# A change to a kernel

A Trainium2 kernel in Tile for eight cores. Each change is traced through the code before it is run; then its result is given, and at the end why.

## The inputs

From the reference program:

~~~python
D_MODEL = 1024
BATCH = 1
SEQ = 512
DEPTH = 1
MIX_WIDTH = D_MODEL
HEAD_DIM = 64
A_WIDTH = D_MODEL // 4
B_WIDTH = D_MODEL // 2
C_WIDTH = D_MODEL // 4
A_HEADS = A_WIDTH // HEAD_DIM
B_HEADS = B_WIDTH // HEAD_DIM
C_GROUPS = C_WIDTH // HEAD_DIM
IN_COLS = 2 * A_WIDTH + 3 * B_WIDTH + 2 * C_WIDTH
CHUNK = 128
MOBA_BLOCK = 256
MOBA_TOPK = 3
Q_BLK = 64
CONV_WIDTH = 31
MEM_LEN = 256
X_HEADS = 4
X_HEAD_DIM = D_MODEL // X_HEADS
D_FF = 4 * D_MODEL
EPS = 1e-6
kernel_name = "hymba_style_gmlp_moba_conformer_hybrid"
_drawn_inputs = setup_float32
def setup_float32(seed: int = 0) -> dict:
    key = jax.random.key(0)
    ks = jax.random.split(key, 24)
    f32 = jnp.float32
    L = DEPTH
    def nrm(k, shape, scale):
        return jax.random.normal(k, shape, f32) * scale
    def gain(k, shape):
        return 1.0 + 0.05 * jax.random.normal(k, shape, f32)
    return {
        "x": nrm(ks[0], (BATCH, SEQ, D_MODEL), 1.0),
        "mem": nrm(ks[1], (BATCH, MEM_LEN, D_MODEL), 1.0),
        "pre_mix_g": gain(ks[2], (L, D_MODEL)),
        "w_in": nrm(ks[3], (L, D_MODEL, IN_COLS), D_MODEL ** -0.5),
        "gate_ln_g": gain(ks[4], (L, A_WIDTH)),
        "gate_ln_b": nrm(ks[5], (L, A_WIDTH), 0.02),
        "w_s": nrm(ks[6], (L, A_HEADS, CHUNK, CHUNK), CHUNK ** -0.5),
        "b_s": nrm(ks[7], (L, A_HEADS, CHUNK), 0.02),
        "w_dw": nrm(ks[8], (L, CONV_WIDTH, C_WIDTH), CONV_WIDTH ** -0.5),
        "b_dw": nrm(ks[9], (L, C_WIDTH), 0.02),
        "conv_gn_g": gain(ks[10], (L, C_WIDTH)),
        "conv_gn_b": nrm(ks[11], (L, C_WIDTH), 0.02),
        "w_out": nrm(ks[12], (L, MIX_WIDTH, D_MODEL), MIX_WIDTH ** -0.5),
        "post_mix_g": gain(ks[13], (L, D_MODEL)),
        "pre_x_g": gain(ks[14], (L, D_MODEL)),
        "mem_g": gain(ks[15], (L, D_MODEL)),
        "w_xq": nrm(ks[16], (L, D_MODEL, D_MODEL), D_MODEL ** -0.5),
        "w_xkv": nrm(ks[17], (L, D_MODEL, 2 * D_MODEL), D_MODEL ** -0.5),
        "w_xo": nrm(ks[18], (L, D_MODEL, D_MODEL), D_MODEL ** -0.5),
        "post_x_g": gain(ks[19], (L, D_MODEL)),
        "pre_ffn_g": gain(ks[20], (L, D_MODEL)),
        "w_ff1": nrm(ks[21], (L, D_MODEL, D_FF), D_MODEL ** -0.5),
        "w_ff2": nrm(ks[22], (L, D_FF, D_MODEL), D_FF ** -0.5),
        "post_ffn_g": gain(ks[23], (L, D_MODEL)),
    }
def setup_float32(seed=0):
    import zlib
    import numpy as np
    out = dict(_drawn_inputs(seed))
    spreads = {}
    factors = {'gate_ln_g': 3.277, 'gate_ln_b': 6.839, 'b_s': 5.301, 'b_dw': 2.715, 'conv_gn_b': 5.599}
    for name, (base, spread) in spreads.items():
        noise = np.random.default_rng([zlib.crc32(name.encode()), seed]).standard_normal(out[name].shape)
        drawn = base * np.exp(spread * noise) if base else spread * noise
        out[name] = __import__('jax').numpy.asarray(drawn.astype(out[name].dtype))
    for name, factor in factors.items():
        out[name] = (out[name] * factor).astype(out[name].dtype)
    return out
def setup_inputs():
    return {k: jnp.asarray(v).astype(jnp.bfloat16) for k, v in setup_float32(0).items()}
~~~

## The kernel

This version passes the check below. Parts that the changes do not touch are left out, as marked.

~~~python
import numpy as np
import ml_dtypes
from concourse import bass, mybir
AXES = ("core_a", "core_b", "hbm")
G8 = [list(range(8))]
NEG = -1.0e30
EPS = 1e-6
def input_shard_spec():
    return {
        "w_ff1": (None, None, AXES),
        "w_ff2": (None, AXES, None),
    }
def _consts():
    bf = ml_dtypes.bfloat16
    i = np.arange(128)
    eye = np.eye(128)
    mask_q = np.where(i[None, :] <= i[:, None], 0.0, NEG)
    mask_k = np.where(i[:, None] <= i[None, :], 0.0, NEG)
    ones = np.ones((128, 128))
    mean = np.full((128, 128), 2.0 ** -10)
    blk64 = (i[:, None] // 64 == i[None, :] // 64) / 64.0
    blk8 = (i[:, None] // 8 == i[None, :] // 8) / 1024.0
    tril = (i[:, None] <= i[None, :]).astype(np.float64)
    sel = np.zeros((128, 128))
    for m in range(128):
        sel[48 + m % 8, m] = 1.0
    sele = np.zeros((128, 128))
    for m in range(16):
        sele[2 * m, m] = 0.5
    for m in range(3):
        sele[32 + m, 16 + m] = 1.0
    ca = np.concatenate([eye, ones], axis=1).astype(bf)
    cb = np.concatenate([mask_q, mask_k, mean, eye - blk64, blk64, blk8, tril, sel], axis=1).astype(bf)
    kaug = np.zeros((8, 64, 512))
    perm = np.zeros((8, 128, 128))
    t = np.arange(512)
    for h in range(8):
        slope8 = 8.0 * 2.0 ** -(h + 1)
        kaug[h, 0] = slope8 * 256 * (t // 256)
        kaug[h, 1] = slope8 * (t % 256)
        par = h % 2
        for m in range(64):
            src = m if par == 0 else (m + 32) % 64
            for u in range(2):
                for v in range(2):
                    perm[h, 64 * u + src, 64 * v + m] = 1.0
    qaug = np.zeros((64, 512))
    qaug[0:2] = 1.0
    return ca, cb, kaug.astype(bf), perm.astype(bf), qaug.astype(bf), sele[:, 0:32].astype(bf)
def kernel(tc, ins, outs):
    nc = tc.nc
    bf = mybir.dt.bfloat16
    f32 = mybir.dt.float32
    AL = mybir.AluOpType
    AF = mybir.ActivationFunctionType
    ET = mybir.EngineType
    X = mybir.AxisListType.X
    V, S, T, P, Y = nc.vector, nc.scalar, nc.tensor, nc.gpsimd, nc.sync
    ds = bass.ds
    ca_np, cb_np, kaug_np, perm_np, qaug_np, sele_np = _consts()
    c_ca = nc.inline_tensor(ca_np, name="c_ca")
    c_cb = nc.inline_tensor(cb_np, name="c_cb")
    c_kaug = nc.inline_tensor(kaug_np, name="c_kaug")
    c_perm = nc.inline_tensor(perm_np, name="c_perm")
    c_qaug = nc.inline_tensor(qaug_np, name="c_qaug")
    c_sele = nc.inline_tensor(sele_np, name="c_sele")
    x_d = ins["x"][0]
    w_in = ins["w_in"][0].rearrange("(k p) c -> p k c", p=128)
    def gate(later, earlier):
        tc.add_manual_dep(later.ins, earlier.ins.name,
                          mybir.DependencyInfo(mybir.DependencyClass.Sync, mybir.DependencyReason.DATA), reason="load order")
    with tc.sbuf_pool(name="sb", bufs=1) as sb, tc.sbuf_pool(name="wk", bufs=2) as wk, \
            tc.psum_pool(name="ps", bufs=1) as ps:
        def t(shape, dt, name):
            return sb.tile(shape, dt, name=name)
        def bank(name, shape=None):
            return ps.tile(shape or [128, 512], f32, tag="p", bufs=7, name=name)
        bsa = t([128, 8, 24], f32, "bsa")
        yall = t([128, 8, 64], bf, "yall")
        kv = t([128, 8, 512], bf, "kv")
        x2a = [t([128, 8, 4, 64], bf, f"x2a{h}") for h in range(2)]
        part = [t([128, 8, 128], bf, f"part{c}") for c in range(4)]
        oa = [t([128, 1024], bf, f"oa{c}") for c in range(4)]
        landing = [bsa, yall, kv, *x2a, *part, *oa]
        with tc.manual_schedule(engines={ET.PE, ET.Activation, ET.DVE, ET.SP, ET.Pool}), \
                tc.collective(replica_groups=G8, shared_outs=[b[:] for b in landing], sems=len(landing)) as cc:
            def exchange(dst, dst_ap, src_ap, **kw):
                j = next(n for n, b in enumerate(landing) if b is dst)
                inc = cc.remote_dma_broadcast_einops(dst_ap, src_ap, remote_sem=cc.sems[j], **kw)
                cc.wait_inc(cc.sems[j], inc, acquire=[dst[:]])
            ca = t([128, 2, 128], bf, "ca")
            eye, ones = ca[:, 0, :], ca[:, 1, :]
# ... lines 93 to 99 left out
            y2 = t([128, 544], bf, "y2")
            V.memset(y2[:], 0.0)
            vaug = t([128, 4, 128], bf, "vaug")
            V.memset(vaug[:], 1.0)
            wcb = t([128, 4], bf, "wcb")
            V.memset(wcb[:], 0.0)
            S.dma_start(out=ca[:].rearrange("p a b -> p (a b)"), in_=c_ca[:, :])
            for i in (1, 3):
                S.dma_start(out=xt[i][:], in_=x_d[128 * i:128 * i + 128, :])
            S.preload_act_table_set("natural_log_exp_and_others")
            vec0 = t([8, 128], bf, "vec0")
            Y.dma_start(out=xt[0][:], in_=x_d[0:128, :])
# ... lines 112 to 119 left out
            wag = t([128, 8, 128], bf, "wag")
            Y.dma_start(out=wag[:, :, 0:64], in_=w_in[:, :, ds(grp * 64 + 2048, 64)])
            Y.dma_start(out=wag[:, :, 64:128], in_=w_in[:, :, ds(grp * 64 + 2304, 64)])
            mem = t([128, 2, 1024], bf, "mem")
            Y.dma_start(out=mem[:], in_=ins["mem"][0].rearrange("(m p) c -> p m c", p=128))
            wqk = t([128, 8, 128], bf, "wqk")
            Y.dma_start(out=wqk[:, :, 0:64], in_=w_in[:, :, ds(pid * 64 + 512, 64)])
            Y.dma_start(out=wqk[:, :, 64:128], in_=w_in[:, :, ds(pid * 64 + 1024, 64)])
            cb = t([128, 8, 128], bf, "cb")
            mask_q, mask_k, mean_m, cen64, blk64, blk8, tril, sel = [cb[:, j, :] for j in range(8)]
            sele = t([128, 32], bf, "sele")
            Y.dma_start(out=cb[:].rearrange("p a b -> p (a b)"), in_=c_cb[:, :])
            qT = t([128, 512], bf, "qT")
            kT = t([128, 512], bf, "kT")
            Y.dma_start(out=qT[64:128, :], in_=c_qaug[:, :])
            Y.dma_start(out=kT[64:128, :], in_=c_kaug[ds(pid, 1), :, :].rearrange("a p t -> (a p) t"))
            wkv = t([128, 8, 256], bf, "wkv")
            w_xkv = ins["w_xkv"][0].rearrange("(k p) c -> p k c", p=128)
            Y.dma_start(out=wkv[:, :, 0:128], in_=w_xkv[:, :, ds(pid * 128, 128)])
            bs = t([128, 1], bf, "bs")
            Y.dma_start(out=bs[:], in_=ins["b_s"][0][ds(grp, 1), :].rearrange("a t -> t a"))
            lng = t([128, 32], bf, "lng")
            lnb = t([128, 32], bf, "lnb")
# ... lines 143 to 159 left out
            wm = ps.tile([128, 512], f32, tag="w", bufs=1, name="wm")
            def heat(n):
                for _ in range(n):
                    T.matmul(wm[:], lhsT=warm[:, 0:128], rhs=warm[:], start=True, stop=True)
# ... lines 164 to 171 left out
            def x_stat(i):
                junk = wk.tile([128, 1024], bf, name="junk")
                acc = ss[i // 2][:, i % 2:i % 2 + 1]
                if i % 2 == 0:
                    V.scalar_tensor_tensor(junk[:], xt[i][:], 2.0 ** -10, xt[i][:], op0=AL.mult, op1=AL.mult, accum_out=acc)
                else:
                    S.activation(junk[:], xt[i][:], AF.Square, scale=1.0 / 32, accum_out=acc)
            def x_rstd(j):
                S.activation(ss[j][:], ss[j][:], AF.Ln, bias=EPS)
                S.activation(ss[j][:], ss[j][:], AF.Exp, scale=-0.5)
                for i in range(2):
                    V.tensor_scalar(dgr[2 * j + i][:], eye, ss[j][:, i:i + 1], None, op0=AL.mult)
            tr = {}
            def x_tr(i):
                pa, pb = bank("tr0"), bank("tr1")
                for k in range(8):
                    T.matmul((pa if k < 4 else pb)[:, 128 * (k % 4):128 * (k % 4) + 128], lhsT=xt[i][:, 128 * k:128 * k + 128],
                             rhs=dgr[i][:], start=(k % 4 == 0), stop=(k % 4 == 3), skip_group_check=True)
                tr[i] = pa, pb
# ... lines 191 to 205 left out
            def va_mm(i):
                if not vab:
                    vab.append(bank("va"))
                for k in range(8):
                    T.matmul(vab[0][:, 128 * i:128 * i + 128], lhsT=hT[:, k, 128 * i:128 * i + 128], rhs=wva[:, k, :],
                             start=(i == 0 and k == 0), stop=(i == 3 and k == 7), skip_group_check=True)
            ag = []
            th = t([64, 2, 256], f32, "th")
            def ag_mm(h):
                ag.append(bank("ag", [128, 256]))
                for k in range(8):
                    T.matmul(ag[h][:], lhsT=wag[:, k, :], rhs=hT[:, k, 256 * h:256 * h + 256], start=(k == 0), stop=(k == 7))
            def gated(h):
                c = 256 * h
                V.scalar_tensor_tensor(y2[0:64, 32 + c:288 + c], th[:, h, :], 1.0, ag[h][0:64, :], op0=AL.add, op1=AL.mult)
                V.tensor_copy(y2[64:128, 31 + c:287 + c], y2[0:64, 32 + c:288 + c])
# ... lines 222 to 244 left out
            va_mm(1)
            ag_mm(0)
            cps = bank("cps", [128, 32])
            T.matmul(cps[:, 0:32], lhsT=cvec[:], rhs=sele[:, 0:32], start=True, stop=True)
            wcol = t([128, 16], f32, "wcol")
            V.tensor_copy(wcol[:], cps[:, 0:16])
            V.tensor_copy(wcb[0:64, 0:3], cps[0:64, 16:19])
            cw = t([128, 16, 64], bf, "cw")
            P.tensor_tensor(cw[:], perm[:, 0:64].unsqueeze(1).broadcast_to([128, 16, 64]),
                            wcol[:].unsqueeze(2).broadcast_to([128, 16, 64]), op=AL.mult)
            va_mm(2)
            va_mm(3)
            va3 = vab[0][:].rearrange("p (i c) -> p i c", i=4)
            S.activation(th[:, 0, :], ag[0][64:128, :], AF.Tanh, scale=0.5)
            mss = t([128, 2], f32, "mss")
            mjunk = [wk.tile([128, 1024], bf, name="junk") for j in range(2)]
            V.scalar_tensor_tensor(mjunk[1][:], mem[:, 1, :], 2.0 ** -10, mem[:, 1, :], op0=AL.mult, op1=AL.mult, accum_out=mss[:, 1:2])
            S.activation(mjunk[0][:], mem[:, 0, :], AF.Square, scale=1.0 / 32, accum_out=mss[:, 0:1])
            vu = t([128, 4, 64], bf, "vu")
            S.activation(vu[:], va3[:, :, 64:128], AF.Gelu)
            gated(0)
            ag_mm(1)
            bst = t([128, 4, 6], f32, "bst")
            for i in range(4):
                last_bn = V.bn_stats(bst[:, i, :], vu[:, i, 0:32])
            exchange(bsa, bsa[:], bst[:].rearrange("p a b -> p (a b)"), repeat="R p f -> S p R f")
            V.tensor_copy(vaug[:, :, 0:64], va3[:, :, 0:64])
            gate(Y.dma_start(out=wkv[:, :, 128:256], in_=w_xkv[:, :, ds(pid * 128 + 1024, 128)]), last_bn)
            wo = t([128, 8, 1024], bf, "wo")
            w_out = ins["w_out"][0]
            wob = w_out[256:768, :].rearrange("(r p) c -> p r c", p=64)
            woa = w_out[0:256, :].rearrange("(r p) c -> p r c", p=32)
            woc = w_out[768:1024, :].rearrange("(r p) c -> p r c", p=32)
            for h in range(2):
                rr = slice(4 * h, 4 * h + 4)
                for dst, src in ((wo[0:64, rr], wob[:, rr]), (wo[64:96, rr], woa[:, rr]), (wo[96:128, rr], woc[:, rr])):
                    Y.dma_start(out=dst, in_=src)
            wxq = t([128, 8, 1024], bf, "wxq")
            w_xq = ins["w_xq"][0].rearrange("(k p) c -> p k c", p=128)
            Y.dma_start(out=wxq[:, 0:3], in_=w_xq[:, 0:3])
            for n, name in enumerate(["pre_mix_g", "post_mix_g", "pre_x_g", "mem_g", "post_x_g", "pre_ffn_g", "post_ffn_g"]):
                Y.dma_start(out=vecs[8 * n:8 * n + 8, :], in_=ins[name][0].rearrange("(k p) -> k p", p=128))
            S.activation(th[:, 1, :], ag[1][64:128, :], AF.Tanh, scale=0.5)
            S.preload_act_table_set("natural_log_exp_and_others")
            qp = [bank("qp", [128, 256]) for h in range(2)]
            for h in range(2):
                for k in range(8):
                    T.matmul(qp[h][:], lhsT=wqk[:, k, :], rhs=hT[:, k, 256 * h:256 * h + 256], start=(k == 0), stop=(k == 7))
            gated(1)
            gps0 = bank("gps0", [128, 8])
            T.matmul(gps0[:], lhsT=vecm[:], rhs=eye[0:8, 0:8], start=True, stop=True)
            g_mem = t([128, 8], f32, "g_mem")
            V.tensor_copy(g_mem[:], gps0[:])
            cps2 = bank("cps2", [128, 4])
            T.matmul(cps2[:, 0:4], lhsT=perm[:], rhs=wcb[:], start=True, stop=True)
            wps = bank("wps", [128, 128])
            T.matmul(wps[:], lhsT=ws[:], rhs=eye, start=True, stop=True)
            V.tensor_copy(kT[0:64, 0:256], qp[0][64:128, :])
            S.activation(qT[0:64, 0:256], qp[0][0:64, :], AF.Copy)
            gnc = t([128, 4], f32, "gnc")
            V.tensor_copy(gnc[:], cps2[:, 0:4])
            wsT = t([128, 128], bf, "wsT")
            V.tensor_tensor(wsT[:], wps[:], tril, op=AL.mult)
            V.tensor_copy(kT[0:64, 256:512], qp[1][64:128, :])
            S.activation(qT[0:64, 256:512], qp[1][0:64, :], AF.Copy)
            yT = t([128, 512], bf, "yT")
            att = {}
            def att_s(i):
                c = slice(128 * i, 128 * i + 128)
                n = 128 * (i + 1)
                sp = bank("sp")
                T.matmul(sp[:, 0:n], lhsT=qT[:, c], rhs=kT[:, 0:n], start=True, stop=False, skip_group_check=True)
                T.matmul(sp[:, c], lhsT=eye, rhs=mask_q, start=False, stop=True, skip_group_check=True)
                mx = t([128, 1], f32, f"mx{i}")
                V.reduce_max(mx[:], sp[:, 0:n], axis=X)
                dg = t([128, 128], bf, f"dg{i}")
                V.tensor_scalar(dg[:], eye, mx[:], -1.0, op0=AL.mult, op1=AL.mult)
                att[i] = dg
            def att_t(i):
                c = slice(128 * i, 128 * i + 128)
                n = 128 * (i + 1)
                dg = att[i]
                tp = bank("tp")
                for j in range(i + 1):
                    T.matmul(tp[:, 128 * j:128 * j + 128], lhsT=kT[:, 128 * j:128 * j + 128], rhs=qT[:, c], start=(j == 0), stop=False,
                             skip_group_check=True)
                T.matmul(tp[:, c], lhsT=eye, rhs=mask_k, start=False, stop=False, skip_group_check=True)
                T.matmul(tp[:, 0:n].rearrange("p (j q) -> p j q", q=128), lhsT=ones, rhs=dg[:].unsqueeze(1).broadcast_to([128, i + 1, 128]),
                         start=False, stop=True, skip_group_check=True)
                pT = t([128, 512], bf, f"pT{i}")
                S.activation(pT[:, 0:n], tp[:, 0:n], AF.Exp, scale=0.125)
                att[i] = pT
            def att_v(i, out, first, last):
                pT = att[i]
                for j in range(i + 1):
                    T.matmul(out, lhsT=vaug[:, j, :], rhs=pT[:, 128 * j:128 * j + 128], start=(first and j == 0), stop=(last and j == i),
                             skip_group_check=True)
            cv = bank("cv", [128, 256])
            def conv(lo, hi):
                for m in range(lo, hi):
                    for hf in range(2):
                        T.matmul(cv[64 * hf:64 * hf + 64, :], lhsT=cw[:, m, :], rhs=y2[:, 256 * hf + 2 * m + 2:256 * hf + 2 * m + 258],
                                 start=(m == 0), stop=(m == 15), tile_position=(0, 64 * hf))
            mT = t([128, 8, 256], bf, "mT")
            def mem_tr(j, hk, on_act):
                mp = bank("mp")
                for k in range(4):
                    T.matmul(mp[:, 128 * k:128 * k + 128], lhsT=mem[:, j, 512 * hk + 128 * k:512 * hk + 128 * k + 128], rhs=eye,
                             start=(k == 0), stop=(k == 3), skip_group_check=True)
                dst = mT[:, 4 * hk:4 * hk + 4, 128 * j:128 * j + 128]
                src = mp[:].rearrange("p (k t) -> p k t", k=4)
                if on_act:
                    S.activation(dst, src, AF.Copy)
                else:
                    V.tensor_copy(dst, src)
            def fold_mem(h):
                c = slice(128 * h, 128 * h + 128)
                P.tensor_tensor(wkv[:, :, c], wkv[:, :, c], g_mem[:].unsqueeze(2).broadcast_to([128, 8, 128]), op=AL.mult)
            fold_mem(0)
            conv(0, 8)
            mv = t([128, 4, 2], f32, "mv")
            bsa4 = bsa[:].rearrange("p r (i s) -> p i r s", i=4)
            bsr = t([128, 4, 48], f32, "bsr")
            rsa = t([128, 4], f32, "rsa")
            dm = t([128, 2, 128], bf, "dm")
            for i in range(4):
                att_s(i)
                if i == 1:
                    V.tensor_copy(bsr[:].rearrange("p i (r s) -> p i r s", r=8), bsa4)
                    for n in range(4):
                        V.bn_aggr(mv[:, n, :], bsr[:, n, :])
                    S.activation(mss[:], mss[:], AF.Ln, bias=EPS)
                    S.activation(mss[:], mss[:], AF.Exp, scale=-0.5)
                    S.activation(rsa[:], mv[:, :, 1], AF.Ln, bias=EPS)
                    S.activation(rsa[:], rsa[:], AF.Exp, scale=-0.5)
            conv(8, 16)
            att_t(0)
            c1 = t([128, 256], bf, "c1")
            S.activation(c1[:], cv[:], AF.Identity, bias=gnc[:, 0:1])
            heat(1)
            mu = bank("mu", [128, 256])
            T.matmul(mu[:], lhsT=cen64, rhs=c1[:], start=True, stop=True)
            sqc = t([128, 256], bf, "sqc")
            S.activation(sqc[:], mu[:], AF.Square)
            att_t(1)
            vr = bank("vr", [128, 256])
            T.matmul(vr[:], lhsT=blk64, rhs=sqc[:], start=True, stop=True)
            rsc = t([128, 256], f32, "rsc")
            S.activation(rsc[:], vr[:], AF.Ln, bias=EPS)
            S.activation(rsc[:], rsc[:], AF.Exp, scale=-0.5)
            vl = t([128, 4, 32], f32, "vl")
            V.tensor_tensor(vl[:], vu[:, :, 0:32], mv[:, :, 0:1].broadcast_to([128, 4, 32]), op=AL.subtract)
            V.tensor_tensor(vl[:], vl[:], rsa[:].unsqueeze(2).broadcast_to([128, 4, 32]), op=AL.mult)
            vlb = t([128, 4, 32], bf, "vlb")
            P.tensor_tensor(vl[:], vl[:], lng[:].unsqueeze(1).broadcast_to([128, 4, 32]), op=AL.mult)
            P.tensor_tensor(vlb[:], vl[:], lnb[:].unsqueeze(1).broadcast_to([128, 4, 32]), op=AL.add)
            fold_mem(1)
            att_t(2)
            xc = t([128, 256], f32, "xc")
            V.scalar_tensor_tensor(xc[:], mu[:], gnc[:, 1:2], rsc[:], op0=AL.mult, op1=AL.mult)
            zc = t([128, 256], f32, "zc")
            V.tensor_scalar(zc[:], xc[:], gnc[:, 2:3], -40.0, op0=AL.add, op1=AL.max)
            att_t(3)
            op3 = [bank("op", [128, 384])]
            for i in range(3):
                att_v(i, op3[0][:, 128 * i:128 * i + 128], i == 0, i == 2)
            S.activation(zc[:], zc[:], AF.Exp, scale=-1.0)
            S.activation(zc[:], zc[:], AF.Ln, bias=1.0)
            S.activation(zc[:], zc[:], AF.Exp, scale=-1.0)
            lr012 = t([64, 384], f32, "lr012")
            S.activation(lr012[:], op3[0][64:128, :], AF.Ln)
            S.activation(lr012[:], lr012[:], AF.Exp, scale=-1.0)
            mxp = bank("mxp", [128, 128])
            T.matmul(mxp[:], lhsT=wsT[:], rhs=vlb[:].rearrange("p a b -> p (a b)"), start=True, stop=True)
            ya = t([128, 4, 32], bf, "ya")
            V.scalar_tensor_tensor(ya[:], mxp[:].rearrange("p (a b) -> p a b", a=4), bs[:], vu[:, :, 32:64], op0=AL.add, op1=AL.mult)
            for j in range(2):
                V.tensor_scalar(dm[:, j, :], eye, mss[:, j:j + 1], None, op0=AL.mult)
            op3.append(bank("op", [128, 128]))
            att_v(3, op3[1][:], True, True)
            yap = bank("yap", [32, 512])
            for i in range(4):
                T.matmul(yap[:, 128 * i:128 * i + 128], lhsT=ya[:, i, :], rhs=eye, start=(i == 0), stop=(i == 3), skip_group_check=True)
            V.tensor_copy(yT[64:96, :], yap[:])
            lr3 = t([64, 128], f32, "lr3")
            S.activation(lr3[:], op3[1][64:128, :], AF.Ln)
            S.activation(lr3[:], lr3[:], AF.Exp, scale=-1.0)
            mem_tr(0, 0, True)
            V.scalar_tensor_tensor(yT[96:128, 0:256], xc[0:32, :], gnc[0:32, 2:3], zc[0:32, :], op0=AL.add, op1=AL.mult)
            V.scalar_tensor_tensor(yT[96:128, 256:512], xc[64:96, :], gnc[64:96, 2:3], zc[64:96, :], op0=AL.add, op1=AL.mult)
            V.tensor_tensor(yT[0:64, 0:384], op3[0][0:64, :], lr012[:], op=AL.mult)
            last_y = V.tensor_tensor(yT[0:64, 384:512], op3[1][0:64, :], lr3[:], op=AL.mult)
            exchange(yall, yall[:], yT[:], rearrange="R p (S t) -> S p R t")
            gate(Y.dma_start(out=wxq[:, 3:8], in_=w_xq[:, 3:8]), last_y)
            mem_tr(0, 1, False)
            mem_tr(1, 0, True)
            mem_tr(1, 1, False)
            heat(3)
            kvs = t([128, 512], bf, "kvs")
            rmb = t([128, 256], f32, "rmb")
            rmp = bank("rmp", [128, 256])
            T.matmul(rmp[:], lhsT=ones, rhs=dm[:].rearrange("p a b -> p (a b)"), start=True, stop=True)
            S.activation(rmb[:], rmp[:], AF.Copy)
            kp = bank("kp", [128, 256])
            for k in range(8):
                T.matmul(kp[:], lhsT=wkv[:, k, 0:128], rhs=mT[:, k, :], start=(k == 0), stop=(k == 7))
            V.tensor_tensor(kvs[:, 0:256], kp[:], rmb[:], op=AL.mult)
            vp = bank("vp", [128, 256])
            for j in range(2):
                for k in range(8):
                    T.matmul(vp[:, 128 * j:128 * j + 128], lhsT=mT[:, k, 128 * j:128 * j + 128], rhs=wkv[:, k, 128:256],
                             start=(j == 0 and k == 0), stop=(j == 1 and k == 7), skip_group_check=True)
            for j in range(2):
                last_kv = S.activation(kvs[:, 256 + 128 * j:384 + 128 * j], vp[:, 128 * j:128 * j + 128], AF.Copy, scale=mss[:, j:j + 1])
            exchange(kv, kv[:], kvs[:], repeat="R p f -> S p R f")
            wxo = t([128, 8, 1024], bf, "wxo")
            w_xo = ins["w_xo"][0].rearrange("(k p) c -> p k c", p=128)
            for h in range(2):
                gate(Y.dma_start(out=wxo[:, 4 * h:4 * h + 4], in_=w_xo[:, 4 * h:4 * h + 4]), last_kv)
# ... lines 464 to 475 left out
            def b8(col, n=64):
                return col.unsqueeze(2).broadcast_to([128, 8, n])
# ... lines 478 to 485 left out
            def proj(w, rhs, name):
                yps = [bank(name, [128, 4, 64]) for h in range(2)]
                for h in range(2):
                    for r in range(8):
                        for m in range(4):
                            T.matmul(yps[h][:, m, :], lhsT=w[:, r, 512 * h + 128 * m:512 * h + 128 * m + 128], rhs=rhs[r // 4][:, r % 4, :],
                                     start=(r == 0 and m == 0), stop=(r == 7 and m == 3), skip_group_check=True)
                return yps
            def b4(col, h):
                return col[:, 4 * h:4 * h + 4].unsqueeze(2).broadcast_to([128, 4, 64])
            def post_norm(yps, gcomb, xgres, name, done, fill, gpost):
                sq = wk.tile([128, 8, 64], bf, name="sq")
                t1 = [wk.tile([128, 4, 64], bf, name=f"t1{h}") for h in range(2)]
                t2 = wk.tile([128, 8, 64], bf, name="t2")
# ... lines 500 to 507 left out
                r = wk.tile([128, 64], f32, name="r")
                S.activation(r[:], sp_[:], AF.Ln, bias=EPS)
                rb = wk.tile([128, 64], bf, name="rb")
# ... lines 511 to 519 left out
            def plain_norm(t2, rb, xres, name):
                oo = t([128, 8, 64], bf, name)
                V.tensor_tensor(t2[:], t2[:], rb[:].unsqueeze(1).broadcast_to([128, 8, 64]), op=AL.mult)
                V.tensor_tensor(oo[:], t2[:], xres, op=AL.add)
                return oo
# ... lines 525 to 586 left out
            def send_x2(og, h, made):
                last_x2.append(made)
                exchange(x2a[h], x2a[h][:].rearrange("p r k t -> p r (k t)"), og[:].rearrange("p k t -> p (k t)"),
                         repeat="R p f -> S p R f")
# ... lines 591 to 606 left out
            for c in range(4):
                j2 = wk.tile([128, 128], bf, name="j2")
# ... lines 609 to 625 left out
            for m in range(4):
                rl = wk.tile([128, 512], bf, name="rl")
# ... lines 628 to 631 left out
            def ff2(c, ms):
                if c not in f2p:
                    f2p[c] = [bank("f2p") for nh in range(2)]
                for m in ms:
                    for nh in range(2):
                        T.matmul(f2p[c][nh][:], lhsT=f1[:, m, 128 * c:128 * c + 128], rhs=wf2[:, m, 512 * nh:512 * nh + 512],
                                 start=(m == 0), stop=(m == 3))
            def ff2_out(c):
                pc = wk.tile([128, 1024], bf, name="pc")
                V.tensor_copy(pc[:, 0:512], f2p[c][0][:])
                last = S.activation(pc[:, 512:1024], f2p[c][1][:], AF.Copy)
                exchange(part[c], part[c][:], pc[:].rearrange("p (g e) -> p g e", g=8), rearrange="R (S t) g e -> S (t g) R e")
                return last
            def fin_sum(c):
# ... lines 646 to 648 left out
                j3 = wk.tile([128, 128], bf, name="j2")
# ... lines 650 to 655 left out
            def fin(c):
# ... lines 657 to 659 left out
                fr = wk.tile([128, 1], f32, name="fr")
                S.activation(fr[:], fm[:, 0:1], AF.Ln, bias=e2[:, c:c + 1])
                S.activation(fr[:], fr[:], AF.Exp, scale=-0.5)
                fo = wk.tile([128, 128], bf, name="fo")
# ... lines 664 to 666 left out
            def store(c):
                return Y.dma_start(out=outs[0][0].rearrange("(r c t) d -> c r t d", r=8, c=4)[c], in_=oa[c][:])
# ... lines 669 to 688 left out
~~~

## The check

Each version is built for the chip and then run in the instruction-level simulator with its race detector on. The run must end, and the outputs must be finite and agree with the reference within bounds. A version can fail by a data race, a semaphore race, a deadlock, NaN or inf, wrong values, a read of memory that it has not written, or a refusal by the build. The simulator fills memory that was never written with NaN and refuses most reads of bytes that still belong to an earlier tile. Tile gives a tile its slot at its first write; tiles of one tag take their slots in the order in which the code first writes them, while other ready work may be reordered; a deadlock over slots is found when the kernel is built. The race detector takes semaphore waits and drains, with what follows from them, as order. Queue order serves between TensorE's matmuls and transposes, except in the row-tile case below; on another engine it does not order a compute instruction's write after an earlier compute instruction's read, whatever the distance. It also counts as data races, when nothing orders them, two engines on one PSUM bank and 32-partition quadrant, reads included; two matmuls from different row tiles of one tiling mode into one bank and quadrant; and two Pool instructions in which different Q7 cores both read or both write the same 16 partitions, the cores being counted from each operand's start partition. A wait on an engine's compute instruction covers its earlier compute instructions. Most reads of SBUF or PSUM bytes last written under another tensor's name are refused, padding included.

## Change 1, to the kernel above

~~~diff
--- before.py
+++ after.py
@@ -17,7 +17,6 @@
     mask_q = np.where(i[None, :] <= i[:, None], 0.0, NEG)
     mask_k = np.where(i[:, None] <= i[None, :], 0.0, NEG)
     ones = np.ones((128, 128))
-    mean = np.full((128, 128), 2.0 ** -10)
     blk64 = (i[:, None] // 64 == i[None, :] // 64) / 64.0
     blk8 = (i[:, None] // 8 == i[None, :] // 8) / 1024.0
     tril = (i[:, None] <= i[None, :]).astype(np.float64)
@@ -29,9 +28,10 @@
         sele[2 * m, m] = 0.5
     for m in range(3):
         sele[32 + m, 16 + m] = 1.0
+    cen = np.eye(64) - 1.0 / 64
     ca = np.concatenate([eye, ones], axis=1).astype(bf)
-    cb = np.concatenate([mask_q, mask_k, mean, eye - blk64, blk64, blk8, tril, sel], axis=1).astype(bf)
-    kaug = np.zeros((8, 64, 512))
+    cb = np.concatenate([mask_q, mask_k, blk64, blk8, tril, sel], axis=1).astype(bf)
+    kaug = np.zeros((8, 2, 512))
     perm = np.zeros((8, 128, 128))
     t = np.arange(512)
     for h in range(8):
@@ -41,12 +41,9 @@
         par = h % 2
         for m in range(64):
             src = m if par == 0 else (m + 32) % 64
-            for u in range(2):
-                for v in range(2):
-                    perm[h, 64 * u + src, 64 * v + m] = 1.0
-    qaug = np.zeros((64, 512))
-    qaug[0:2] = 1.0
-    return ca, cb, kaug.astype(bf), perm.astype(bf), qaug.astype(bf), sele[:, 0:32].astype(bf)
+            perm[h, [src, 64 + src], 64 + m] = 1.0
+            perm[h, [src, 64 + src], 0:64] = cen[m]
+    return ca, cb, kaug.astype(bf), perm.astype(bf), sele[:, 0:32].astype(bf)
 def kernel(tc, ins, outs):
     nc = tc.nc
     bf = mybir.dt.bfloat16
@@ -57,12 +54,11 @@
     X = mybir.AxisListType.X
     V, S, T, P, Y = nc.vector, nc.scalar, nc.tensor, nc.gpsimd, nc.sync
     ds = bass.ds
-    ca_np, cb_np, kaug_np, perm_np, qaug_np, sele_np = _consts()
+    ca_np, cb_np, kaug_np, perm_np, sele_np = _consts()
     c_ca = nc.inline_tensor(ca_np, name="c_ca")
     c_cb = nc.inline_tensor(cb_np, name="c_cb")
     c_kaug = nc.inline_tensor(kaug_np, name="c_kaug")
     c_perm = nc.inline_tensor(perm_np, name="c_perm")
-    c_qaug = nc.inline_tensor(qaug_np, name="c_qaug")
     c_sele = nc.inline_tensor(sele_np, name="c_sele")
     x_d = ins["x"][0]
     w_in = ins["w_in"][0].rearrange("(k p) c -> p k c", p=128)
@@ -77,11 +73,12 @@
             return ps.tile(shape or [128, 512], f32, tag="p", bufs=7, name=name)
         bsa = t([128, 8, 24], f32, "bsa")
         yall = t([128, 8, 64], bf, "yall")
+        mT = t([128, 256, 8], bf, "mT")
         kv = t([128, 8, 512], bf, "kv")
         x2a = [t([128, 8, 4, 64], bf, f"x2a{h}") for h in range(2)]
         part = [t([128, 8, 128], bf, f"part{c}") for c in range(4)]
         oa = [t([128, 1024], bf, f"oa{c}") for c in range(4)]
-        landing = [bsa, yall, kv, *x2a, *part, *oa]
+        landing = [bsa, mT, yall, kv, *x2a, *part, *oa]
         with tc.manual_schedule(engines={ET.PE, ET.Activation, ET.DVE, ET.SP, ET.Pool}), \
                 tc.collective(replica_groups=G8, shared_outs=[b[:] for b in landing], sems=len(landing)) as cc:
             def exchange(dst, dst_ap, src_ap, **kw):
@@ -101,8 +98,10 @@
             V.memset(y2[:], 0.0)
             vaug = t([128, 4, 128], bf, "vaug")
             V.memset(vaug[:], 1.0)
-            wcb = t([128, 4], bf, "wcb")
+            wcb = t([128, 2], bf, "wcb")
             V.memset(wcb[:], 0.0)
+            mean_m = t([128, 128], bf, "mean_m")
+            V.memset(mean_m[:], 2.0 ** -10)
             S.dma_start(out=ca[:].rearrange("p a b -> p (a b)"), in_=c_ca[:, :])
             for i in (1, 3):
                 S.dma_start(out=xt[i][:], in_=x_d[128 * i:128 * i + 128, :])
@@ -120,22 +119,23 @@
             wag = t([128, 8, 128], bf, "wag")
             Y.dma_start(out=wag[:, :, 0:64], in_=w_in[:, :, ds(grp * 64 + 2048, 64)])
             Y.dma_start(out=wag[:, :, 64:128], in_=w_in[:, :, ds(grp * 64 + 2304, 64)])
-            mem = t([128, 2, 1024], bf, "mem")
-            Y.dma_start(out=mem[:], in_=ins["mem"][0].rearrange("(m p) c -> p m c", p=128))
+            memo = t([32, 1024], bf, "memo")
+            Y.dma_start(out=memo[:], in_=ins["mem"][0][ds(pid * 32, 32), :])
             wqk = t([128, 8, 128], bf, "wqk")
             Y.dma_start(out=wqk[:, :, 0:64], in_=w_in[:, :, ds(pid * 64 + 512, 64)])
             Y.dma_start(out=wqk[:, :, 64:128], in_=w_in[:, :, ds(pid * 64 + 1024, 64)])
-            cb = t([128, 8, 128], bf, "cb")
-            mask_q, mask_k, mean_m, cen64, blk64, blk8, tril, sel = [cb[:, j, :] for j in range(8)]
+            cb = t([128, 6, 128], bf, "cb")
+            mask_q, mask_k, blk64, blk8, tril, sel = [cb[:, j, :] for j in range(6)]
             sele = t([128, 32], bf, "sele")
             Y.dma_start(out=cb[:].rearrange("p a b -> p (a b)"), in_=c_cb[:, :])
-            qT = t([128, 512], bf, "qT")
-            kT = t([128, 512], bf, "kT")
-            Y.dma_start(out=qT[64:128, :], in_=c_qaug[:, :])
-            Y.dma_start(out=kT[64:128, :], in_=c_kaug[ds(pid, 1), :, :].rearrange("a p t -> (a p) t"))
+            qT = t([66, 512], bf, "qT")
+            kT = t([66, 512], bf, "kT")
+            V.memset(qT[64:66, :], 1.0)
+            Y.dma_start(out=kT[64:66, :], in_=c_kaug[ds(pid, 1), :, :].rearrange("a p t -> (a p) t"))
             wkv = t([128, 8, 256], bf, "wkv")
             w_xkv = ins["w_xkv"][0].rearrange("(k p) c -> p k c", p=128)
             Y.dma_start(out=wkv[:, :, 0:128], in_=w_xkv[:, :, ds(pid * 128, 128)])
+            Y.dma_start(out=wkv[:, :, 128:256], in_=w_xkv[:, :, ds(pid * 128 + 1024, 128)])
             bs = t([128, 1], bf, "bs")
             Y.dma_start(out=bs[:], in_=ins["b_s"][0][ds(grp, 1), :].rearrange("a t -> t a"))
             lng = t([128, 32], bf, "lng")
@@ -246,67 +246,51 @@
             ag_mm(0)
             cps = bank("cps", [128, 32])
             T.matmul(cps[:, 0:32], lhsT=cvec[:], rhs=sele[:, 0:32], start=True, stop=True)
-            wcol = t([128, 16], f32, "wcol")
-            V.tensor_copy(wcol[:], cps[:, 0:16])
-            V.tensor_copy(wcb[0:64, 0:3], cps[0:64, 16:19])
-            cw = t([128, 16, 64], bf, "cw")
-            P.tensor_tensor(cw[:], perm[:, 0:64].unsqueeze(1).broadcast_to([128, 16, 64]),
-                            wcol[:].unsqueeze(2).broadcast_to([128, 16, 64]), op=AL.mult)
+            wcol = t([128, 17], f32, "wcol")
+            V.tensor_copy(wcol[:], cps[:, 0:17])
+            V.tensor_copy(wcb[0:64, 0:2], cps[0:64, 17:19])
+            cw = t([128, 17, 64], bf, "cw")
+            P.tensor_tensor(cw[:], perm[:, 0:64].unsqueeze(1).broadcast_to([128, 17, 64]),
+                            wcol[:].unsqueeze(2).broadcast_to([128, 17, 64]), op=AL.mult)
+            ag_mm(1)
             va_mm(2)
             va_mm(3)
             va3 = vab[0][:].rearrange("p (i c) -> p i c", i=4)
             S.activation(th[:, 0, :], ag[0][64:128, :], AF.Tanh, scale=0.5)
-            mss = t([128, 2], f32, "mss")
-            mjunk = [wk.tile([128, 1024], bf, name="junk") for j in range(2)]
-            V.scalar_tensor_tensor(mjunk[1][:], mem[:, 1, :], 2.0 ** -10, mem[:, 1, :], op0=AL.mult, op1=AL.mult, accum_out=mss[:, 1:2])
-            S.activation(mjunk[0][:], mem[:, 0, :], AF.Square, scale=1.0 / 32, accum_out=mss[:, 0:1])
+            gated(0)
+            S.activation(th[:, 1, :], ag[1][64:128, :], AF.Tanh, scale=0.5)
+            gated(1)
+            mss = t([32, 1], f32, "mss")
+            mjunk = wk.tile([128, 1024], bf, name="junk")
+            S.activation(mjunk[0:32, :], memo[:], AF.Square, scale=1.0 / 32, accum_out=mss[:])
             vu = t([128, 4, 64], bf, "vu")
             S.activation(vu[:], va3[:, :, 64:128], AF.Gelu)
-            gated(0)
-            ag_mm(1)
+            S.preload_act_table_set("natural_log_exp_and_others")
             bst = t([128, 4, 6], f32, "bst")
             for i in range(4):
                 last_bn = V.bn_stats(bst[:, i, :], vu[:, i, 0:32])
             exchange(bsa, bsa[:], bst[:].rearrange("p a b -> p (a b)"), repeat="R p f -> S p R f")
-            V.tensor_copy(vaug[:, :, 0:64], va3[:, :, 0:64])
-            gate(Y.dma_start(out=wkv[:, :, 128:256], in_=w_xkv[:, :, ds(pid * 128 + 1024, 128)]), last_bn)
             wo = t([128, 8, 1024], bf, "wo")
             w_out = ins["w_out"][0]
             wob = w_out[256:768, :].rearrange("(r p) c -> p r c", p=64)
             woa = w_out[0:256, :].rearrange("(r p) c -> p r c", p=32)
             woc = w_out[768:1024, :].rearrange("(r p) c -> p r c", p=32)
-            for h in range(2):
+            def load_wo(h):
                 rr = slice(4 * h, 4 * h + 4)
-                for dst, src in ((wo[0:64, rr], wob[:, rr]), (wo[64:96, rr], woa[:, rr]), (wo[96:128, rr], woc[:, rr])):
-                    Y.dma_start(out=dst, in_=src)
+                return [Y.dma_start(out=dst, in_=src)
+                        for dst, src in ((wo[0:64, rr], wob[:, rr]), (wo[64:96, rr], woa[:, rr]), (wo[96:128, rr], woc[:, rr]))]
+            load_wo(0)
+            gate(Y.dma_start(out=wo[0:64, 4:8], in_=wob[:, 4:8]), last_bn)
             wxq = t([128, 8, 1024], bf, "wxq")
             w_xq = ins["w_xq"][0].rearrange("(k p) c -> p k c", p=128)
-            Y.dma_start(out=wxq[:, 0:3], in_=w_xq[:, 0:3])
-            for n, name in enumerate(["pre_mix_g", "post_mix_g", "pre_x_g", "mem_g", "post_x_g", "pre_ffn_g", "post_ffn_g"]):
-                Y.dma_start(out=vecs[8 * n:8 * n + 8, :], in_=ins[name][0].rearrange("(k p) -> k p", p=128))
-            S.activation(th[:, 1, :], ag[1][64:128, :], AF.Tanh, scale=0.5)
-            S.preload_act_table_set("natural_log_exp_and_others")
             qp = [bank("qp", [128, 256]) for h in range(2)]
-            for h in range(2):
+            def qk_mm(h):
                 for k in range(8):
                     T.matmul(qp[h][:], lhsT=wqk[:, k, :], rhs=hT[:, k, 256 * h:256 * h + 256], start=(k == 0), stop=(k == 7))
-            gated(1)
-            gps0 = bank("gps0", [128, 8])
-            T.matmul(gps0[:], lhsT=vecm[:], rhs=eye[0:8, 0:8], start=True, stop=True)
-            g_mem = t([128, 8], f32, "g_mem")
-            V.tensor_copy(g_mem[:], gps0[:])
-            cps2 = bank("cps2", [128, 4])
-            T.matmul(cps2[:, 0:4], lhsT=perm[:], rhs=wcb[:], start=True, stop=True)
-            wps = bank("wps", [128, 128])
-            T.matmul(wps[:], lhsT=ws[:], rhs=eye, start=True, stop=True)
-            V.tensor_copy(kT[0:64, 0:256], qp[0][64:128, :])
-            S.activation(qT[0:64, 0:256], qp[0][0:64, :], AF.Copy)
-            gnc = t([128, 4], f32, "gnc")
-            V.tensor_copy(gnc[:], cps2[:, 0:4])
-            wsT = t([128, 128], bf, "wsT")
-            V.tensor_tensor(wsT[:], wps[:], tril, op=AL.mult)
-            V.tensor_copy(kT[0:64, 256:512], qp[1][64:128, :])
-            S.activation(qT[0:64, 256:512], qp[1][0:64, :], AF.Copy)
+            def qk_out(h):
+                c = slice(256 * h, 256 * h + 256)
+                V.tensor_copy(kT[0:64, c], qp[h][64:128, :])
+                S.activation(qT[0:64, c], qp[h][0:64, :], AF.Copy)
             yT = t([128, 512], bf, "yT")
             att = {}
             def att_s(i):
@@ -343,119 +327,120 @@
             def conv(lo, hi):
                 for m in range(lo, hi):
                     for hf in range(2):
-                        T.matmul(cv[64 * hf:64 * hf + 64, :], lhsT=cw[:, m, :], rhs=y2[:, 256 * hf + 2 * m + 2:256 * hf + 2 * m + 258],
-                                 start=(m == 0), stop=(m == 15), tile_position=(0, 64 * hf))
-            mT = t([128, 8, 256], bf, "mT")
-            def mem_tr(j, hk, on_act):
-                mp = bank("mp")
-                for k in range(4):
-                    T.matmul(mp[:, 128 * k:128 * k + 128], lhsT=mem[:, j, 512 * hk + 128 * k:512 * hk + 128 * k + 128], rhs=eye,
-                             start=(k == 0), stop=(k == 3), skip_group_check=True)
-                dst = mT[:, 4 * hk:4 * hk + 4, 128 * j:128 * j + 128]
-                src = mp[:].rearrange("p (k t) -> p k t", k=4)
-                if on_act:
-                    S.activation(dst, src, AF.Copy)
-                else:
-                    V.tensor_copy(dst, src)
-            def fold_mem(h):
-                c = slice(128 * h, 128 * h + 128)
-                P.tensor_tensor(wkv[:, :, c], wkv[:, :, c], g_mem[:].unsqueeze(2).broadcast_to([128, 8, 128]), op=AL.mult)
-            fold_mem(0)
+                        T.matmul(cv[64 * hf:64 * hf + 64, :] if m < 16 else cv[64 * hf:64 * hf + 64, :].rearrange("p (a t) -> p a t", a=2),
+                                 lhsT=cw[:, m, :], start=(m == 0), stop=(m == 16), tile_position=(0, 64 * hf),
+                                 rhs=y2[:, 256 * hf + 2 * m + 2:256 * hf + 2 * m + 258] if m < 16 else
+                                 ones.unsqueeze(1).broadcast_to([128, 2, 128]))
+            qk_mm(0)
+            qk_out(0)
+            gps0 = bank("gps0", [128, 8])
+            T.matmul(gps0[:], lhsT=vecm[:], rhs=eye[0:8, 0:8], start=True, stop=True)
+            cps2 = bank("cps2", [128, 2])
+            for hf in range(2):
+                T.matmul(cps2[64 * hf:64 * hf + 64, :], lhsT=perm[:, 64:128], rhs=wcb[:], start=True, stop=True, tile_position=(0, 64 * hf))
+            g_mem = t([128, 8], f32, "g_mem")
+            V.tensor_copy(g_mem[:], gps0[:])
+            gnc = t([128, 2], f32, "gnc")
+            V.tensor_copy(gnc[:], cps2[:])
             conv(0, 8)
+            S.activation(mss[:], mss[:], AF.Ln, bias=EPS)
+            S.activation(mss[:], mss[:], AF.Exp, scale=-0.5)
+            dm = t([32, 32], bf, "dm")
+            V.tensor_scalar(dm[:], eye[0:32, 0:32], mss[:], None, op0=AL.mult)
+            att_s(0)
+            att_s(1)
+            qk_mm(1)
+            qk_out(1)
+            mp = bank("mp", [128, 8, 32])
+            for k in range(8):
+                T.matmul(mp[:, k, :], lhsT=memo[:, 128 * k:128 * k + 128], rhs=dm[:], start=(k == 0), stop=(k == 7), skip_group_check=True)
+            mo = t([128, 32, 8], bf, "mo")
+            last_m = V.tensor_tensor(mo[:].rearrange("p t k -> p k t"), mp[:], g_mem[:].unsqueeze(2).broadcast_to([128, 8, 32]), op=AL.mult)
+            exchange(mT, mT[:].rearrange("p (r t) k -> p r (t k)", r=8), mo[:].rearrange("p t k -> p (t k)"), repeat="R p f -> S p R f")
+            gate(Y.dma_start(out=wo[64:96, 4:8], in_=woa[:, 4:8]), last_m)
+            Y.dma_start(out=wo[96:128, 4:8], in_=woc[:, 4:8])
+            Y.dma_start(out=wxq[:, 0:4], in_=w_xq[:, 0:4])
+            for n, name in enumerate(["pre_mix_g", "post_mix_g", "pre_x_g", "mem_g", "post_x_g", "pre_ffn_g", "post_ffn_g"]):
+                Y.dma_start(out=vecs[8 * n:8 * n + 8, :], in_=ins[name][0].rearrange("(k p) -> k p", p=128))
+            conv(8, 17)
             mv = t([128, 4, 2], f32, "mv")
             bsa4 = bsa[:].rearrange("p r (i s) -> p i r s", i=4)
             bsr = t([128, 4, 48], f32, "bsr")
             rsa = t([128, 4], f32, "rsa")
-            dm = t([128, 2, 128], bf, "dm")
-            for i in range(4):
-                att_s(i)
-                if i == 1:
-                    V.tensor_copy(bsr[:].rearrange("p i (r s) -> p i r s", r=8), bsa4)
-                    for n in range(4):
-                        V.bn_aggr(mv[:, n, :], bsr[:, n, :])
-                    S.activation(mss[:], mss[:], AF.Ln, bias=EPS)
-                    S.activation(mss[:], mss[:], AF.Exp, scale=-0.5)
-                    S.activation(rsa[:], mv[:, :, 1], AF.Ln, bias=EPS)
-                    S.activation(rsa[:], rsa[:], AF.Exp, scale=-0.5)
-            conv(8, 16)
+            V.tensor_copy(vaug[:, :, 0:64], va3[:, :, 0:64])
+            V.tensor_copy(bsr[:].rearrange("p i (r s) -> p i r s", r=8), bsa4)
+            for n in range(4):
+                V.bn_aggr(mv[:, n, :], bsr[:, n, :])
+            S.activation(rsa[:], mv[:, :, 1], AF.Ln, bias=EPS)
+            S.activation(rsa[:], rsa[:], AF.Exp, scale=-0.5)
+            sqc = t([128, 256], bf, "sqc")
+            S.activation(sqc[:], cv[:], AF.Square)
+            att_s(2)
+            att_s(3)
             att_t(0)
-            c1 = t([128, 256], bf, "c1")
-            S.activation(c1[:], cv[:], AF.Identity, bias=gnc[:, 0:1])
-            heat(1)
-            mu = bank("mu", [128, 256])
-            T.matmul(mu[:], lhsT=cen64, rhs=c1[:], start=True, stop=True)
-            sqc = t([128, 256], bf, "sqc")
-            S.activation(sqc[:], mu[:], AF.Square)
             att_t(1)
             vr = bank("vr", [128, 256])
             T.matmul(vr[:], lhsT=blk64, rhs=sqc[:], start=True, stop=True)
             rsc = t([128, 256], f32, "rsc")
             S.activation(rsc[:], vr[:], AF.Ln, bias=EPS)
             S.activation(rsc[:], rsc[:], AF.Exp, scale=-0.5)
+            xc = t([128, 256], f32, "xc")
+            V.scalar_tensor_tensor(xc[:], cv[:], gnc[:, 0:1], rsc[:], op0=AL.mult, op1=AL.mult)
+            zc = t([128, 256], f32, "zc")
+            V.tensor_scalar(zc[:], xc[:], gnc[:, 1:2], -40.0, op0=AL.add, op1=AL.max)
+            zb = t([128, 256], f32, "zb")
             vl = t([128, 4, 32], f32, "vl")
             V.tensor_tensor(vl[:], vu[:, :, 0:32], mv[:, :, 0:1].broadcast_to([128, 4, 32]), op=AL.subtract)
             V.tensor_tensor(vl[:], vl[:], rsa[:].unsqueeze(2).broadcast_to([128, 4, 32]), op=AL.mult)
             vlb = t([128, 4, 32], bf, "vlb")
             P.tensor_tensor(vl[:], vl[:], lng[:].unsqueeze(1).broadcast_to([128, 4, 32]), op=AL.mult)
             P.tensor_tensor(vlb[:], vl[:], lnb[:].unsqueeze(1).broadcast_to([128, 4, 32]), op=AL.add)
-            fold_mem(1)
+            P.tensor_scalar(zb[64:96, :], xc[64:96, :], gnc[64:96, 1:2], None, op0=AL.add)
             att_t(2)
-            xc = t([128, 256], f32, "xc")
-            V.scalar_tensor_tensor(xc[:], mu[:], gnc[:, 1:2], rsc[:], op0=AL.mult, op1=AL.mult)
-            zc = t([128, 256], f32, "zc")
-            V.tensor_scalar(zc[:], xc[:], gnc[:, 2:3], -40.0, op0=AL.add, op1=AL.max)
             att_t(3)
+            S.activation(zc[:], zc[:], AF.Exp, scale=-1.0)
+            S.activation(zc[:], zc[:], AF.Ln, bias=1.0)
+            S.activation(zc[:], zc[:], AF.Exp, scale=-1.0)
+            wps = bank("wps", [128, 128])
+            T.matmul(wps[:], lhsT=ws[:], rhs=eye, start=True, stop=True)
+            wsT = t([128, 128], bf, "wsT")
+            V.tensor_tensor(wsT[:], wps[:], tril, op=AL.mult)
             op3 = [bank("op", [128, 384])]
             for i in range(3):
                 att_v(i, op3[0][:, 128 * i:128 * i + 128], i == 0, i == 2)
-            S.activation(zc[:], zc[:], AF.Exp, scale=-1.0)
-            S.activation(zc[:], zc[:], AF.Ln, bias=1.0)
-            S.activation(zc[:], zc[:], AF.Exp, scale=-1.0)
+            op3.append(bank("op", [128, 128]))
+            att_v(3, op3[1][:], True, True)
             lr012 = t([64, 384], f32, "lr012")
             S.activation(lr012[:], op3[0][64:128, :], AF.Ln)
             S.activation(lr012[:], lr012[:], AF.Exp, scale=-1.0)
+            lr3 = t([64, 128], f32, "lr3")
+            S.activation(lr3[:], op3[1][64:128, :], AF.Ln)
+            S.activation(lr3[:], lr3[:], AF.Exp, scale=-1.0)
             mxp = bank("mxp", [128, 128])
             T.matmul(mxp[:], lhsT=wsT[:], rhs=vlb[:].rearrange("p a b -> p (a b)"), start=True, stop=True)
             ya = t([128, 4, 32], bf, "ya")
             V.scalar_tensor_tensor(ya[:], mxp[:].rearrange("p (a b) -> p a b", a=4), bs[:], vu[:, :, 32:64], op0=AL.add, op1=AL.mult)
-            for j in range(2):
-                V.tensor_scalar(dm[:, j, :], eye, mss[:, j:j + 1], None, op0=AL.mult)
-            op3.append(bank("op", [128, 128]))
-            att_v(3, op3[1][:], True, True)
             yap = bank("yap", [32, 512])
             for i in range(4):
                 T.matmul(yap[:, 128 * i:128 * i + 128], lhsT=ya[:, i, :], rhs=eye, start=(i == 0), stop=(i == 3), skip_group_check=True)
+            V.scalar_tensor_tensor(yT[96:128, 0:256], xc[0:32, :], gnc[0:32, 1:2], zc[0:32, :], op0=AL.add, op1=AL.mult)
+            P.tensor_tensor(yT[96:128, 256:512], zb[64:96, :], zc[64:96, :], op=AL.mult)
             V.tensor_copy(yT[64:96, :], yap[:])
-            lr3 = t([64, 128], f32, "lr3")
-            S.activation(lr3[:], op3[1][64:128, :], AF.Ln)
-            S.activation(lr3[:], lr3[:], AF.Exp, scale=-1.0)
-            mem_tr(0, 0, True)
-            V.scalar_tensor_tensor(yT[96:128, 0:256], xc[0:32, :], gnc[0:32, 2:3], zc[0:32, :], op0=AL.add, op1=AL.mult)
-            V.scalar_tensor_tensor(yT[96:128, 256:512], xc[64:96, :], gnc[64:96, 2:3], zc[64:96, :], op0=AL.add, op1=AL.mult)
             V.tensor_tensor(yT[0:64, 0:384], op3[0][0:64, :], lr012[:], op=AL.mult)
             last_y = V.tensor_tensor(yT[0:64, 384:512], op3[1][0:64, :], lr3[:], op=AL.mult)
             exchange(yall, yall[:], yT[:], rearrange="R p (S t) -> S p R t")
-            gate(Y.dma_start(out=wxq[:, 3:8], in_=w_xq[:, 3:8]), last_y)
-            mem_tr(0, 1, False)
-            mem_tr(1, 0, True)
-            mem_tr(1, 1, False)
-            heat(3)
+            gate(Y.dma_start(out=wxq[:, 4:8], in_=w_xq[:, 4:8]), last_y)
             kvs = t([128, 512], bf, "kvs")
-            rmb = t([128, 256], f32, "rmb")
-            rmp = bank("rmp", [128, 256])
-            T.matmul(rmp[:], lhsT=ones, rhs=dm[:].rearrange("p a b -> p (a b)"), start=True, stop=True)
-            S.activation(rmb[:], rmp[:], AF.Copy)
             kp = bank("kp", [128, 256])
             for k in range(8):
-                T.matmul(kp[:], lhsT=wkv[:, k, 0:128], rhs=mT[:, k, :], start=(k == 0), stop=(k == 7))
-            V.tensor_tensor(kvs[:, 0:256], kp[:], rmb[:], op=AL.mult)
+                T.matmul(kp[:], lhsT=wkv[:, k, 0:128], rhs=mT[:, :, k], start=(k == 0), stop=(k == 7))
             vp = bank("vp", [128, 256])
             for j in range(2):
                 for k in range(8):
-                    T.matmul(vp[:, 128 * j:128 * j + 128], lhsT=mT[:, k, 128 * j:128 * j + 128], rhs=wkv[:, k, 128:256],
+                    T.matmul(vp[:, 128 * j:128 * j + 128], lhsT=mT[:, 128 * j:128 * j + 128, k], rhs=wkv[:, k, 128:256],
                              start=(j == 0 and k == 0), stop=(j == 1 and k == 7), skip_group_check=True)
-            for j in range(2):
-                last_kv = S.activation(kvs[:, 256 + 128 * j:384 + 128 * j], vp[:, 128 * j:128 * j + 128], AF.Copy, scale=mss[:, j:j + 1])
+            V.tensor_copy(kvs[:, 0:256], kp[:])
+            last_kv = S.activation(kvs[:, 256:512], vp[:], AF.Copy)
             exchange(kv, kv[:], kvs[:], repeat="R p f -> S p R f")
             wxo = t([128, 8, 1024], bf, "wxo")
             w_xo = ins["w_xo"][0].rearrange("(k p) c -> p k c", p=128)
~~~

### Trace

1. Diff in order.
 - `_consts`: `cb` falls from 8 to 6 blocks, `kaug` to 2 rows, `qaug` goes. `perm` columns 0:64 now hold centring rows, 64:128 the permutation.
 - `mT` becomes a landing buffer [128,256,8], second in `landing`, so one more semaphore.
 - `wcb` [128,2]; `mean_m` by memset; `memo` [32,1024] replaces `mem`; `qT`/`kT` have 66 rows; `wkv` loads without its gate.
 - `wcol`/`cw` gain a 17th column; `ag_mm(1)`, `gated(1)` and the table preload move earlier; `vaug` moves later.
 - `wo`/`wxq` loads are re-gated; `qk_mm`, `qk_out`; conv gets a bias step m=16; `cps2` is two column tiles; `gnc` [128,2].
 - New `dm` [32,32], `mp` [128,8,32], `mo`, exchange of `mT`. `c1`, `mu`, `mem_tr`, `fold_mem`, `rmb` go.
 - New Pool work: `P.tensor_scalar(zb[64:96, :], ...)` and `P.tensor_tensor(yT[96:128, 256:512], ...)`.

2. Centring. `perm[h, [src, 64 + src], 0:64] = cen[m]` gives output j the sum over m of cen[m,j] times channel src(m). The entries 63/64 and -1/64 are exact in bf16. So `cv` is already centred, and `sqc` = Square(cv) followed by `blk64` is the variance. The old path did this with `c1` and `cen64`.

3. Does the bias step add the bias once? For m=16, `cw[:, 16, :]` is perm times `wcol[:, 16]`, and the moving operand is `ones` as [128,2,128], 256 columns, the shape of the split `cv`. Rows 0:64 carry the bias. Rows 64:128 carry `cps[64:128, 16]`, which the old code never used. It comes from `cvec`, whose fill is in lines left out. The matmul already read all of `cvec`, so those bytes are written; whether they are zero is not visible. This is left undecided and carries no verdict.

4. Conv groups. m=0 starts and m=16 stops, for hf=0 and 1 at partitions 0:64 and 64:128. The Trainium skill's PSUM page puts the zero region at bank × written quadrants, so hf=1's start leaves hf=0's bits alone. `cps2` uses the same split. Both have row tile 0, so no row-tile clash arises.

5. 66 rows. `V.memset(qT[64:66, :], 1.0)` and the `kaug` DMA write rows 64:66 of both operands; `qk_out` writes 0:64. `att_s(0)` reads columns 0:128 and `att_s(1)` up to 256, all written by `qk_out(0)`; `att_s(2)` comes after `qk_out(1)`. Every byte is written first.

6. Memory path. `memo` rows are `ds(pid * 32, 32)`, 8 × 32 = 256. `mss` is [32,1]; Ln then Exp with scale -0.5 gives the reciprocal root; `dm` scales `eye[0:32, 0:32]`. `mp[:, k, :]` for k=0 starts the bank, k=1..7 land on disjoint columns with clear bits and overwrite, and k=7 stops. `mo` multiplies by `g_mem` per (p,k). The exchange places 256 contiguous elements (t k) in slot r of 8, and 8 × 256 = 2048 = 256·8. `kp` reads `mT[:, :, k]` and `vp` `mT[:, 128 * j:128 * j + 128, k]`, matching that layout. The `cc.wait_inc(..., acquire=[dst[:]])` on its own semaphore covers the arrival, with j found by identity, so inserting into the list only renumbers. Dropping `rmb` and the scale on `vp` is consistent, because normalisation is already in `mo`.

7. Do the seven slots of tag `p` deadlock? First writes run: va, ag0, cps, ag1, qp0, gps0, cps2, cv, sp0, sp1, qp1, mp, sp2, sp3, tp0. `va` stays live until the late `vaug` copy, and `cv` until `xc`. When `cv` is first written, ag0, cps and ag1 have readers already earlier in their queues (`gated(0)`, the `wcol`/`wcb` copies, `gated(1)`), so free slots exist. Strict rotation would ask `cv` for va's slot, but allocation is from a pool of free slots. Near tp0 the long-lived ones are cv and perhaps sp2 and sp3, below seven. No cycle appears.

8. Bank sharing between engines. `vu` (ACT) and `vaug` (DVE) both read `va`: `bn_stats` on DVE reads `vu`, and `vaug` follows it on that queue, so the wait orders them. `sqc` (ACT) and `xc` (DVE) both read `cv`: sqc → `vr` → `rsc` → `xc` is a chain. `qp` and `op` readers use 0:64 and 64:128, different quadrants.

9. New Pool instructions. The queue around them reads:
 `P.tensor_tensor(vl[:], vl[:], lng...)`
 `P.tensor_tensor(vlb[:], vl[:], lnb...)`
 `P.tensor_scalar(zb[64:96, :], xc[64:96, :], gnc[64:96, 1:2], ...)`
 `P.tensor_tensor(yT[96:128, 256:512], zb[64:96, :], zc[64:96, :], ...)`
 No operand lies in PSUM: xc, gnc, zb, zc and yT are all SBUF. `xc` and `gnc` are written by DVE, `zc` finally by ACT, each by name before the read.

10. Which cores touch which partitions? `vlb` starts at partition 0, so partitions 64–79 belong to core 4 and 80–95 to core 5, for reading `vl` and writing `vlb`. `zb` starts at 64, so counted from the operand's start, 64–79 belong to core 0 and 80–95 to core 1, for reading `xc`/`gnc` and writing `zb`. So different cores both read and both write the same two groups of 16 partitions. The check counts that as a data race unless ordered; since two reads count, its test cannot rest on shared bytes.

11. Is there a wait between them? `zb` depends on `xc` and `gnc`, both DVE results; DVE computed `xc` before `vl`, so those waits say nothing about Pool's `vlb`. The `vlb` instruction waits on the Pool `vl` product, but that covers the instruction before it, not `vlb` itself. The reader of `vlb` is the `mxp` matmul, and nothing returns from it to `zb`. The Trainium skill's GPSIMD page says consecutive Pool instructions are no barrier between cores: a core starts the next once its own share is done. Core 0 may therefore enter `zb` while cores 4 and 5 are still in `vlb`. The pair stands unordered.

12. The next pair: the `yT` product reads `zb`, a Pool result, so a wait on `zb` is required. That covers the earlier Pool instructions too, including `vlb`. Its write to 96–127 by cores 0 and 1 is thus ordered after `vlb`'s cores 6 and 7. Any later Pool compute would be in lines left out.

13. Tail. DVE writes `yT` rows 0:64, 64:96 and 96:128 columns 0:256; Pool writes columns 256:512, disjoint. `exchange(yall, ...)` reads all of `yT` and follows both writers by data dependence.

14. Weighing. Layouts, bank use and slots hold on the printed lines; the upper half of the bias row stays unseen. The finding is `zb` beside `vlb` on Pool, where the core mapping shifts from 4/5 to 0/1 on partitions 64–95 with no wait between. It rests on data dependences that no schedule changes. The forecast is a data race, tempered only by whether the builder adds an order that the printed code does not show.

Verdict before the run: it fails with a data race (chance of passing: 23 in 100).

### Result

The version passed the check.

## Why change 1 passed

A near version was refused by the build:

~~~text
AssertionError: matmul: the stationary operand (lhsT) lowers to [[2048, 128], [256, 4], [1, 32]], which must be a [K, M] pattern with exactly one free dimension (got 3 dims including the partition dim); slice or rearrange lhsT so its free dims merge (the compiler back end: "RHS AP can only have one free dimension")
~~~

From that version to this one:

~~~diff
--- before.py
+++ after.py
@@ -74,5 +74,5 @@
         bsa = t([128, 8, 24], f32, "bsa")
         yall = t([128, 8, 64], bf, "yall")
-        mT = t([128, 8, 8, 32], bf, "mT")
+        mT = t([128, 256, 8], bf, "mT")
         kv = t([128, 8, 512], bf, "kv")
         x2a = [t([128, 8, 4, 64], bf, f"x2a{h}") for h in range(2)]
@@ -355,7 +355,7 @@
             for k in range(8):
                 T.matmul(mp[:, k, :], lhsT=memo[:, 128 * k:128 * k + 128], rhs=dm[:], start=(k == 0), stop=(k == 7), skip_group_check=True)
-            mo = t([128, 8, 32], bf, "mo")
-            last_m = V.tensor_tensor(mo[:], mp[:], g_mem[:].unsqueeze(2).broadcast_to([128, 8, 32]), op=AL.mult)
-            exchange(mT, mT[:].rearrange("p r k t -> p r (k t)"), mo[:].rearrange("p k t -> p (k t)"), repeat="R p f -> S p R f")
+            mo = t([128, 32, 8], bf, "mo")
+            last_m = V.tensor_tensor(mo[:].rearrange("p t k -> p k t"), mp[:], g_mem[:].unsqueeze(2).broadcast_to([128, 8, 32]), op=AL.mult)
+            exchange(mT, mT[:].rearrange("p (r t) k -> p r (t k)", r=8), mo[:].rearrange("p t k -> p (t k)"), repeat="R p f -> S p R f")
             gate(Y.dma_start(out=wo[64:96, 4:8], in_=woa[:, 4:8]), last_m)
             Y.dma_start(out=wo[96:128, 4:8], in_=woc[:, 4:8])
@@ -434,9 +434,9 @@
             kp = bank("kp", [128, 256])
             for k in range(8):
-                T.matmul(kp[:].rearrange("p (r t) -> p r t", r=8), lhsT=wkv[:, k, 0:128], rhs=mT[:, :, k, :], start=(k == 0), stop=(k == 7))
+                T.matmul(kp[:], lhsT=wkv[:, k, 0:128], rhs=mT[:, :, k], start=(k == 0), stop=(k == 7))
             vp = bank("vp", [128, 256])
             for j in range(2):
                 for k in range(8):
-                    T.matmul(vp[:, 128 * j:128 * j + 128], lhsT=mT[:, 4 * j:4 * j + 4, k, :], rhs=wkv[:, k, 128:256],
+                    T.matmul(vp[:, 128 * j:128 * j + 128], lhsT=mT[:, 128 * j:128 * j + 128, k], rhs=wkv[:, k, 128:256],
                              start=(j == 0 and k == 0), stop=(j == 1 and k == 7), skip_group_check=True)
             V.tensor_copy(kvs[:, 0:256], kp[:])
~~~

The new operand most exposed to refusal is the stationary one of `vp`. The deciding rule comes from the near version's message: `lhsT` must lower to [K, M] with exactly one free dimension.

There `mT` was [128, 8, 8, 32], so `mT[:, 4 * j:4 * j + 4, k, :]` lowered to [[2048, 128], [256, 4], [1, 32]]. Token blocks lay 256 elements apart with k between them, and the two free dims could not merge.

Here `mT = t([128, 256, 8], bf, "mT")` puts k innermost. `mT[:, 128 * j:128 * j + 128, k]` is therefore 128 tokens at step 8: one free dimension, with the same 2048 elements per row.

The order has to change on the sending side too. `mo` becomes [128, 32, 8], is written through `"p t k -> p k t"`, and goes out as 256 elements (t k) into `"p (r t) k -> p r (t k)"`. Core r thus fills tokens 32r to 32r+31, and `mT[:, :, k]` gives `kp` all 256.

The arrival is held by `acquire=[dst[:]]`: `cc.wait_inc` stops no engine, but later reads of `mT` wait for the count.

For the Pool pair `vlb` and `zb` the run reported no race. What orders them is not printed; likely Tile adds the wait. No chip run shows it.

The trace in hindsight. Step 11 went wrong. "The pair stands unordered" rested only on data dependences through tiles. The core counts of step 10 are right: partitions 64 to 95 are cores 4 and 5 for `vlb`, cores 0 and 1 for `zb`, and the hazard is real on trn2. But Tile generates the semaphores, so the absence of a tile dependence does not prove the absence of a wait. Step 14 named that very doubt, "whether the builder adds an order", and still gave 23. The printed code alone does not show the wait; it gave grounds for an open question, not for a finding.

Step 6 checked the order of bytes in `mT` but not whether each slice is a legal matmul operand. Writing out `mT[:, 128 * j:128 * j + 128, k]` as one step of 8, count 128, would have closed that place.

Step 12's claim that reading `zb` requires a wait holds, although `zb` is written and read from start partition 64, by the same cores. The same holds for step 11's wait of `vlb` on `vl`, although both start at partition 0. Step 12's conclusion, that the `yT` product comes after `vlb`, agrees with the run.

To carry over. When a change moves a matmul's stationary operand to a new layout, write its slice as step and count pairs and check that one free dimension remains, then check the sender's order against it. Under Tile, treat a Pool core-mapping clash without a data dependence as an open question about the generated waits, not as a certain race.
